# A change to a kernel

A Trainium2 kernel in Tile. Each change is traced through the code before it is run; then its result is given, and at the end why.

## The inputs

From the reference program:

~~~python
D_MODEL = 2048
BATCH = 1
SEQ = 1024
DEPTH = 1
ATTN_HEAD_DIM = 64
ATTN_WIDTH = D_MODEL // 2
ATTN_HEADS = ATTN_WIDTH // ATTN_HEAD_DIM
ATTN_KV_HEADS = ATTN_HEADS // 4
ATTN_GROUP = ATTN_HEADS // ATTN_KV_HEADS
ATTN_KV_COLS = ATTN_KV_HEADS * ATTN_HEAD_DIM
WINDOW = 128
BLOCK = 128
HALO = -(-WINDOW // BLOCK)
N_BUCKETS = 32
MAX_DISTANCE = 128
RET_WIDTH = D_MODEL - ATTN_WIDTH
RET_HEADS = 8
RET_VAL_DIM = RET_WIDTH // RET_HEADS
RET_KEY_DIM = RET_VAL_DIM // 2
RET_QK_COLS = RET_HEADS * RET_KEY_DIM
CHUNK = 128
ROPE_BASE = 10000.0
MIX_WIDTH = ATTN_WIDTH + RET_WIDTH
SPLIT_SIZES = (ATTN_WIDTH, ATTN_KV_COLS, ATTN_KV_COLS, ATTN_WIDTH,
               RET_QK_COLS, RET_QK_COLS, RET_WIDTH, RET_WIDTH)
IN_WIDTH = sum(SPLIT_SIZES)
EPS = 1e-6
kernel_name = 'hymba_swa_retention_block'
_drawn_inputs = setup_inputs
def setup_inputs(seed: int = 0) -> dict:
    key = jax.random.key(seed)
    ks = jax.random.split(key, 12)
    f32 = jnp.float32
    x = jax.random.normal(ks[0], (BATCH, SEQ, D_MODEL), f32)
    norm_w = 1.0 + 0.02 * jax.random.normal(ks[1], (DEPTH, D_MODEL), f32)
    w_in = jax.random.normal(ks[2], (DEPTH, D_MODEL, IN_WIDTH), f32) * D_MODEL ** -0.5
    attn_sink = 0.5 * jax.random.normal(ks[3], (DEPTH, ATTN_HEADS), f32)
    rel_bias = 0.1 * jax.random.normal(ks[4], (N_BUCKETS, ATTN_HEADS), f32)
    attn_out_norm_w = 1.0 + 0.02 * jax.random.normal(ks[5], (DEPTH, ATTN_WIDTH), f32)
    scales = jnp.log(2.0 ** (5.0 + jnp.arange(RET_HEADS, dtype=f32)) - 1.0)
    ret_decay_fwd = scales[None] + 0.05 * jax.random.normal(ks[6], (DEPTH, RET_HEADS), f32)
    ret_decay_bwd = scales[None] + 0.05 * jax.random.normal(ks[7], (DEPTH, RET_HEADS), f32)
    ret_gn_w = 1.0 + 0.02 * jax.random.normal(ks[8], (DEPTH, RET_WIDTH), f32)
    w_out = jax.random.normal(ks[9], (DEPTH, MIX_WIDTH, D_MODEL), f32) * MIX_WIDTH ** -0.5
    final_norm_w = 1.0 + 0.02 * jax.random.normal(ks[10], (D_MODEL,), f32)
    return {'x': x, 'norm_w': norm_w, 'w_in': w_in, 'attn_sink': attn_sink,
            'rel_bias': rel_bias, 'attn_out_norm_w': attn_out_norm_w,
            'ret_decay_fwd': ret_decay_fwd, 'ret_decay_bwd': ret_decay_bwd,
            'ret_gn_w': ret_gn_w, 'w_out': w_out, 'final_norm_w': final_norm_w}
def setup_inputs(seed=0):
    import zlib
    import numpy as np
    out = dict(_drawn_inputs(seed))
    spreads = {}
    factors = {'attn_sink': 8.0, 'attn_out_norm_w': 7.398, 'ret_gn_w': 8.0, 'final_norm_w': 2.863}
    for name, (base, spread) in spreads.items():
        noise = np.random.default_rng([zlib.crc32(name.encode()), seed]).standard_normal(out[name].shape)
        drawn = base * np.exp(spread * noise) if base else spread * noise
        out[name] = __import__('jax').numpy.asarray(drawn.astype(out[name].dtype))
    for name, factor in factors.items():
        out[name] = (out[name] * factor).astype(out[name].dtype)
    return out
~~~

## The kernel

This version passes the check below. Parts that the changes do not touch are left out, as marked.

~~~python
from collections import deque
from contextlib import ExitStack
import concourse.bass as bass
import concourse.tile as tile
from concourse import mybir
from concourse._compat import with_exitstack
from concourse.masks import make_identity
F32 = mybir.dt.float32
F32R = mybir.dt.float32r
AF = mybir.ActivationFunctionType
ALU = mybir.AluOpType
PSUM = bass.MemoryType.PSUM
DRAM = bass.MemoryType.DRAM
S, D, E = 1024, 2048, 5632
NK = D // 128
NT = S // 128
EPS = 1e-6
ATT, RET = 0, 1024
NT2 = 6
STD = [("ka", 0), ("va", 0), ("qa", 0), ("qa", 1), ("qa", 2), ("qa", 3)]
FAST = [("ga", 0), ("qk", 0), ("vr", 0), ("gr", 0), ("qk", 1), ("vr", 1), ("gr", 1), ("ga", 1)]
FAST += [("qk", 2), ("vr", 2), ("gr", 2), ("qk", 3), ("vr", 3), ("gr", 3), ("ga", 2), ("ga", 3)]
ROWS = [0, 1, 8, 9, 2, 3, 10, 11, 12, 13, 4, 5, 14, 15, 6, 7]
NS, NF = len(STD), len(FAST)
W_STD = 8 * NS
W_ALL = W_STD + 4 * NF
@with_exitstack
def hybrid_block(ctx: ExitStack, tc: tile.TileContext, a: dict, out: bass.AP):
    nc = tc.nc
    V, A, G, T, SP = nc.vector, nc.scalar, nc.gpsimd, nc.tensor, nc.sync
    dram = ctx.enter_context(tc.tile_pool(name="dram", bufs=1, space=DRAM))
    gd = dram.tile([2048, S], F32, name="gd")
    md = dram.tile([2048, S], F32, name="md")
    mpd = dram.tile([8, 128, 2, S], F32, name="mpd")
    kd = dram.tile([256, S], F32, name="kd")
    vd = dram.tile([4, 128, 8, 64], F32, name="vd")
    br = dram.tile([16, 512], F32, name="br")
    bd = dram.tile([16, 128, 512], F32, name="bd")
    dd = dram.tile([8, 128, 128], F32, name="dd")
    qdd = dram.tile([4, 128, 2, 128], F32, name="qdd")
    rbd = dram.tile([128, S], F32, name="rbd")
    qsd = dram.tile([8, 2, 128, S], F32, name="qsd")
    cd = dram.tile([28, 128, 512], F32, name="cd")
    xd = dram.tile([16, 128, 512], F32, name="xd")
    yd = dram.tile([NF, 4, 128, 512], F32, name="yd")
    rqk = dram.tile([4, 2, 128, S], F32, name="rqk")
    vrd = dram.tile([4, 128, 8, 256], F32, name="vrd")
    cp = ctx.enter_context(tc.tile_pool(name="const", bufs=1))
    hp = ctx.enter_context(tc.tile_pool(name="h", bufs=1))
    wp = ctx.enter_context(tc.tile_pool(name="w", bufs=1))
    com = ctx.enter_context(tc.tile_pool(name="com", bufs=1))
    ps = ctx.enter_context(tc.tile_pool(name="ps", bufs=1, space=PSUM))
    ph_ctx = ctx.enter_context(ExitStack())
    stp = ph_ctx.enter_context(tc.tile_pool(name="start", bufs=1))
    hT = hp.tile([128, 28, 1024], F32R, name="hT")
    ident = cp.tile([128, 128], F32, name="ident")
    nw = cp.tile([128, NK], F32, name="nw")
    ew = cp.tile([128, 16], F32, name="ew")
    nsink = cp.tile([128, 16], F32, name="nsink")
    sink = cp.tile([128, 16], F32, name="sink")
    kdec = cp.tile([128, 16], F32, name="kdec")
    cdec = cp.tile([128, 16], F32, name="cdec")
    rcol = cp.tile([128, 8], F32, name="rcol")
    mhalf = cp.tile([128, 8], F32, name="mhalf")
    ones = cp.tile([128, 2], F32, name="ones")
    cnt = [0]
    phase = [stp]
    def nm(p):
        cnt[0] += 1
        return f"{p}{cnt[0]}"
    pend, given, serial = deque(), {}, {}
    def out_of(pool, shape, dt, tag, bufs):
        n = given[tag] = given.get(tag, -1) + 1
        last = max((k for k, x in enumerate(pend) if x[2][0] == tag and x[2][1] <= n - bufs), default=-1)
        for _ in range(last + 1):
            pend.popleft()[1]()
        t = pool.tile(shape, dt, tag=tag, name=nm(tag + "_"), bufs=bufs)
        serial[t.name] = (tag, n)
        return t
    def store(dst, src, t, then=None, delay=7):
        def go():
            SP.dma_start(dst, src)
            if then is not None:
                then()
        pend.append((pt[0] + delay, go, serial[t.name]))
    def store_now(dst, src, then=None):
        A.dma_start(dst, src)
        if then is not None:
            then()
    def held(t, bufs):
        tag, n = serial[t.name]
        return t
    def flush(everything=False):
        while pend and (everything or pend[0][0] <= pt[0]):
            pend.popleft()[1]()
    def t2(dt=F32):
        return out_of(com, [128, 512], dt, "t2", NT2)
    def et_(tag):
        return out_of(com, [128, 512], F32, tag, 3 if tag == "e2" else 2)
    def rt(dt):
        return wp.tile([128, 512], dt, tag="r", name=nm("r"), bufs=8)
    def wpair(i):
        return w_high(), w_low()
    def w_high():
        return wp.tile([128, 512], F32R, tag="wh", name=nm("wh"), bufs=3)
    def w_low():
        return wp.tile([128, 512], F32R, tag="wl", name=nm("wl"), bufs=3)
    def small(k, tag, bufs=1):
        return phase[0].tile([128, k], F32, tag=tag, name=nm(tag), bufs=bufs)
    def psum(tag, bufs):
        return ps.tile([128, 512], F32, tag=tag, name=nm("ps" + tag), bufs=bufs)
    def pS():
        return psum("ST", 3)
    def pT():
        return psum("ST", 3)
    def pO():
        return psum("O", 1)
    def pM():
        return [psum("Ma", 2), psum("Ma", 2), psum("Mb", 2), psum("Mb", 2)]
    def tt(eng, o, x, y, op):
        eng.tensor_tensor(o, x, y, op)
    def stt(eng, o, x, s, y, op0, op1):
        eng.scalar_tensor_tensor(o, x, s, y, op0, op1)
    def split(o_hi, o_lo, x, eng=None):
        A.copy(o_hi, x)
        tt(eng or V, o_lo, x, o_hi.bitcast(F32), ALU.subtract)
    def rsqrt_small(v, k, tag, bufs=1):
        y = small(k, tag + "y", bufs)
        t = small(k, tag + "t", bufs)
        tt(G, y, v, mhalf[:, :k], ALU.pow)
        newton(t, v, y)
        return y, t
    def newton(t, v, y):
        tt(V, t, v, y, ALU.mult)
        tt(V, t, t, y, ALU.mult)
        V.tensor_scalar(t, t, -0.5, 1.5, ALU.mult, ALU.add)
# ... lines 137 to 152 left out
    def w_src(i):
        if i >= W_ALL:
            i -= W_ALL
            return a["w_out"][(16 * (i // 16) + ROWS[i % 16] if i < 64 else i) % 64]
        if i >= W_STD:
            return a["w_half"][i - W_STD]
        u, j = divmod(i, 8)
        return a["w_in"][8 * u + (j + 7) % 8 if u == NS - 1 else i]
    def w_load(i):
        if i < n_w[0] and i not in wraw and i not in wsp:
            if i < W_STD:
                r = et_("e11")
            elif i < W_ALL:
                r = rt(F32)
            else:
                r = et_(("e11", "e2", "e12", "e2", "e11", "e12", "e2")[(i - W_ALL) % 7])
            SP.dma_start(r, w_src(i))
            wraw[i] = r
    def w_split(i):
        if i < n_w[0] and i not in wsp:
            hi, lo = wpair(i)
            split(hi, lo, wraw.pop(i), G if i < W_ALL else V)
            wsp[i] = (hi, lo)
    jobs, aux, post = deque(), deque(), deque()
    step = [0]
    done = set()
    def pump(queue, n):
        while queue and n > 0:
            g, wait = queue[0]
            if wait is not None:
                if callable(wait):
                    if not wait():
                        return
                elif step[0] < wait:
                    return
            try:
# ... lines 189 to 226 left out
    def drain(queue, until):
        while until not in done:
            if not queue:
                flush(True)
                if until is None or until in done:
                    return
            g, _ = queue[0]
            try:
                queue[0] = (g, next(g))
            except StopIteration:
                queue.popleft()
    xraw, xrest = {}, {}
    def t4():
        return out_of(stp, [128, 1024], F32, "t4", 5)
    def x_load(k):
        if k < NK:
            xraw[k] = t4()
            if k:
                SP.dma_start(xraw[k], a["xT"][k])
            else:
                for z in range(2):
                    SP.dma_start(xraw[k][:, 512 * z : 512 * z + 512], a["xT"][k][:, 512 * z : 512 * z + 512])
    def hx(k, part, c0, c1):
        if k < 14:
            return hT[:, 2 * k + part, c0:c1]
        z = c0 // 512
        return xrest[k, part, z][:, c0 - 512 * z : c1 - 512 * z]
# ... lines 254 to 270 left out
    def setup():
        make_identity(nc, ident)
        SP.dma_start(ew, a["ew"])
        sb = a["attn_sink"]
        SP.dma_start(sink, bass.AP(tensor=sb.tensor, offset=sb.offset, ap=[[0, 128], [1, 16]]))
        G.memset(mhalf, -0.5)
        V.tensor_scalar(nsink, sink, -1.0, None, ALU.mult)
        yield
# ... lines 279 to 291 left out
    def bias_copies(g):
        yield ready("rows")
        for h in range(4 * g, 4 * g + 4):
            r = t2()
            b0 = br[h : h + 1, 0:512]
            SP.dma_start(r, bass.AP(tensor=b0.tensor, offset=b0.offset, ap=[[0, 128], [1, 512]]))
            yield
            yield
            store(bd[h], r, r, (lambda: done.add(("bias", g))) if h % 4 == 3 else None, 1)
            yield
    def sumsq():
        ssq = small(16, "ssq")
        tiles = {}
# ... lines 305 to 322 left out
        for _ in range(7):
# ... lines 324 to 329 left out
    def decay():
# ... lines 331 to 359 left out
        yield
        A.activation(cdec, lg[:, :16], AF.Exp, scale=128.0)
        V.tensor_scalar(kdec[:, 0:8], lg[:, 0:8], jc[:, 0:1], None, ALU.mult)
        V.tensor_scalar(kdec[:, 8:16], lg[:, 8:16], jc[:, 1:2], None, ALU.mult)
# ... lines 364 to 369 left out
        for h in range(8):
            t = t2()
            o = t[:, 0:128]
            V.tensor_scalar(o, ab[:, 0:128], lg[:, h : h + 1], None, ALU.mult)
            stt(V, o, ab[:, 128:256], lg[:, 8 + h : 9 + h], o, ALU.mult, ALU.add)
            A.activation(o, o, AF.Exp)
            V.tensor_scalar(o, o, 0.125, None, ALU.mult)
            store(dd[h], o, t)
            if h % 2:
                yield
        for p in range(4):
            t = t2()
            o = t[:, 0:256]
            A.activation(o[:, 0:128], ab[:, 256:384], AF.Exp, scale=lg[:, 16 + p : 17 + p])
            A.activation(o[:, 128:256], ab[:, 384:512], AF.Exp, scale=lg[:, 20 + p : 21 + p])
            store(qdd[p], o.rearrange("p (d i) -> p d i", d=2), t, (lambda: done.add("decay")) if p == 3 else None)
            if p % 2:
                yield
    def combine():
        loaded = {}
        def load(j):
            loaded[j] = [t4() for _ in range(2)]
            for y in range(2):
                SP.dma_start(loaded[j][y], a["xT"][4 * y + j])
# ... lines 394 to 408 left out
            def less(p, x, y):
                c = out_of(stp, [128, 512], F32, "crow", 8)
                tt(V, c, x, y, ALU.subtract)
                store(cd[4 * p + j], c, c)
                return c
# ... lines 414 to 423 left out
    def normalise_rest():
        loaded = {}
        for i in range(8 + 2):
# ... lines 427 to 430 left out
            if i >= 2:
                x = loaded.pop(i - 2)
                for z in range(2):
                    y = x[:, 512 * z : 512 * z + 512]
# ... lines 435 to 437 left out
    def k_post(tiles):
        while "rb" not in done:
            yield
        for b, t in enumerate(tiles):
            et, hf = b // 2, b % 2
            stt(V, t, t, 0.125, rb[hf], ALU.mult, ALU.mult)
            store(kd[128 * et : 128 * et + 128, 512 * hf : 512 * hf + 512], t, t)
            yield
    def q_post(i, tiles):
        for b, t in enumerate(tiles):
            et, hf = b // 2, b % 2
            for part in range(2):
                x = t2(F32R)
                if part == 0:
                    A.copy(x, t)
                    hi = x
                else:
                    tt(V, x, t, hi.bitcast(F32), ALU.subtract)
                last = (lambda: done.add(("qa", i))) if b == 3 and part else None
                store(qsd[2 * i + et, part, :, 512 * hf : 512 * hf + 512], x.bitcast(F32), x, last)
            yield
    acc = [None]
    def attn_job(g):
        att = phase[0]
        def k4(dt):
            return att.tile([128, 1024], dt, tag="k4", name=nm("k4_"), bufs=3)
        kh, kl, vs = k4(F32R), k4(F32R), k4(F32R)
        bias, qj, P, PT, st, dg = {}, {}, {}, {}, {}, {}
        def load_bias(h):
            bias[h] = att.tile([128, 384], F32, tag="bias", name=nm("bias"), bufs=3)
            b0 = bd[4 * g + h : 4 * g + h + 1, 0:1, 127:128]
            SP.dma_start(bias[h], bass.AP(tensor=b0.tensor, offset=b0.offset, ap=[[511, 128], [1, 384]]))
        def q_load(b2):
            pr, n = divmod(2 * b2, 8)
            q = att.tile([128, 2, 256], F32R, tag="qj", name=nm("qj"), bufs=2)
            for part in range(2):
                src = qsd[2 * g + pr, part, :, 128 * n : 128 * n + 256]
                SP.dma_start(q[64 * part : 64 * part + 64].bitcast(F32), src.rearrange("(c d) t -> d c t", c=2))
            qj[b2] = q
        load_bias(0)
        load_bias(1)
# ... lines 479 to 483 left out
        for _ in range(4):
            yield
        vr3 = vs3[:, :, 64:128].bitcast(F32)
        for hf in range(2):
            sl = slice(512 * hf, 512 * hf + 512)
            A.copy(kh[:, sl], kl[:, sl].bitcast(F32))
        A.copy(vs3[:, :, 0:64], vr3)
        yield
        for hf in range(2):
            sl = slice(512 * hf, 512 * hf + 512)
            tt(V, kl[:, sl], kl[:, sl].bitcast(F32), kh[:, sl].bitcast(F32), ALU.subtract)
        tt(V, vs3[:, :, 64:128], vr3, vs3[:, :, 0:64].bitcast(F32), ALU.subtract)
        def divide(j):
            b, c = divmod(j, 2)
            d = att.tile([128, 128], F32, tag="dg", name=nm("dg"), bufs=3)
            sums = st[b][1]
            if c == 0:
                V.reciprocal(sums, sums)
            else:
                st.pop(b)
            V.tensor_scalar(d, ident, sums[:, c : c + 1], None, ALU.mult)
            dg[j] = d
        yield
        for t in range(32 + 8):
            if t >= 6 and t % 2 == 0 and (t - 6) // 2 < 16:
                b = (t - 6) // 2
                pr, n = divmod(b, 8)
                m0, m1 = max(n - 1, 0), min(n + 2, 8)
                hi, lo = PT.pop(b)
                o = pO()
                for i in range(m1 - m0):
                    T.matmul(o[:, :256], vs3[:, m0 + i, :], hi[:, i, :, :], start=(i == 0), stop=False)
                    T.matmul(o[:, :256], vs3[:, m0 + i, :], lo[:, i, :, :], start=False, stop=(i == m1 - m0 - 1))
                u = out_of(att, [128, 2, 128], F32, "u", 2)
                A.copy(u.rearrange("p h q -> p (h q)"), o[:, :256])
                last = (lambda: done.add(("attn", g))) if b == 15 else None
                store_now(mpd[2 * g + pr, :, :, 128 * n : 128 * n + 128], u, last)
            if t >= 4 and t - 4 < 32:
                j = t - 4
                b, c = divmod(j, 2)
                pr, n = divmod(b, 8)
                nk = min(n + 2, 8) - max(n - 1, 0)
                x, d = P.pop(j), dg.pop(j)
                p = pT()
                for i in range(nk):
                    c0 = slice(128 * i, 128 * i + 128)
                    T.matmul(p[:, c0], x[:, c0], d, start=(i == 0), stop=True, skip_group_check=True)
                if c == 0:
                    PT[b] = tuple(
                        att.tile([128, 3, 2, 128], F32R, tag=w, name=nm(w), bufs=1) for w in ("PTh", "PTl")
                    )
                hi, lo = PT[b]
                p3 = p.rearrange("p (k q) -> p k q", q=128)[:, :nk, :]
                A.copy(hi[:, :nk, c, :], p3)
                tt(V, lo[:, :nk, c, :], p3, hi[:, :nk, c, :].bitcast(F32), ALU.subtract)
            if t < 32:
                b, c = divmod(t, 2)
                pr, n = divmod(b, 8)
                head = 4 * g + 2 * pr + c
                m0, m1 = max(n - 1, 0), min(n + 2, 8)
                W, k0 = 128 * (m1 - m0), 128 * (m0 - n + 1)
                q = qj[b // 2][:, c, 128 * (n % 2) : 128 * (n % 2) + 128]
                p = pS()
                T.matmul(p[:, :W], q, kh[:, 128 * m0 : 128 * m1], start=True, stop=False)
                T.matmul(p[:, :W], q, kl[:, 128 * m0 : 128 * m1], start=False, stop=True)
                if c == 0:
                    st[b] = tuple(small(2, w, 4) for w in ("nmx", "sums"))
                nmx, sums = st[b]
                x = att.tile([128, 388], F32, tag="P", name=nm("P"), bufs=4)
                V.tensor_copy(x[:, W : W + 1], nsink[:, head : head + 1])
                P[t] = x
                V.tensor_tensor_reduce(
                    x[:, :W], p[:, :W], bias[2 * pr + c][:, k0 : k0 + W], -1.0, nsink[:, head : head + 1],
                    ALU.add, ALU.min, nmx[:, c : c + 1],
                )
                A.activation(
                    x[:, : W + 1], x[:, : W + 1], AF.Exp, bias=nmx[:, c : c + 1], scale=-1.0, accum_out=sums[:, c : c + 1]
                )
                if t in (4, 16):
                    load_bias(2 if t == 4 else 3)
                if t % 4 == 1 and t + 3 < 32:
                    q_load(t // 4 + 1)
            if t >= 2 and t - 2 < 32:
                divide(t - 2)
            yield
    def attn_sum(g):
        for _ in range(3):
            yield
        for kk in (2 * g, 2 * g + 1):
            for hf in range(2):
                sl = slice(512 * hf, 512 * hf + 512)
                x, y = t2(), t2()
                for part, z in ((0, x), (1, y)):
                    SP.dma_start(z, mpd[kk, 64 * part : 64 * part + 64, :, sl].rearrange("d h t -> (d h) t"))
                for _ in range(5):
                    yield
                tt(V, x, x, y, ALU.add)
                last = (lambda: done.add(("sum", g))) if kk % 2 and hf else None
                store(md[128 * kk : 128 * kk + 128, sl], x, x, last)
                if kk:
                    A.activation(y, x, AF.Square)
                    tt(G, acc[0][:, sl], acc[0][:, sl], y, ALU.add)
                else:
                    A.activation(acc[0][:, sl], x, AF.Square)
                yield
    def attn_norm():
        v = small(8, "anv")
        p = pS()
        for t in range(8):
            T.matmul(
                p[:, 2 * t : 2 * t + 2], acc[0][:, 128 * t : 128 * t + 128], ones,
                start=(t == 0), stop=True, skip_group_check=True,
            )
        V.tensor_scalar(v, p[:, 0:16].rearrange("p (t z) -> p t z", z=2)[:, :, 0], 1.0 / 1024, EPS, ALU.mult, ALU.add)
        y, t = rsqrt_small(v, 8, "an")
        tt(V, y, y, t, ALU.mult)
        for _ in range(5):
            yield
        rA = phase[0].tile([128, 1024], F32, tag="k4", name="rA", bufs=3)
        col_to_rows(y, [rA[:, 0:512], rA[:, 512:1024]])
        SP.dma_start(rbd, rA)
        done.add("attn_norm")
        yield
    def ret_job(p):
        rp = phase[0]
        def r4(tag):
            return rp.tile([128, 1024], F32, tag=tag, name=nm(tag), bufs=1)
        rq, rk = r4("rq"), r4("rk")
        vt = rp.tile([128, 8, 256], F32, tag="vt", name=nm("vt"))
        SP.dma_start(rk, rqk[p, 1])
        SP.dma_start(rq, rqk[p, 0])
        SP.dma_start(vt, vrd[p])
        dt = rp.tile([128, 2, 128], F32, tag="dt", name=nm("dt"))
        SP.dma_start(dt, dd[2 * p : 2 * p + 2].rearrange("h j i -> j h i"))
        qd = rp.tile([128, 2, 128], F32, tag="qd", name=nm("qd"))
        SP.dma_start(qd, qdd[p])
        yield
        yield
        kT, SD, ST, QS, O = {}, {}, {}, {}, {}
        kcol = kdec.rearrange("p (d h) -> p h d", d=2)[:, 2 * p : 2 * p + 2, :]
        def k_tr(h):
            q = pT()
            for c in range(4):
                T.transpose(q[:, 128 * c : 128 * c + 128], rk[:, 512 * h + 128 * c : 512 * h + 128 * c + 128], ident)
            kT[h] = r4("kT")
            dst = kT[h].rearrange("p (c a d x) -> p c a d x", c=4, a=2, d=2)
            src = q.rearrange("p (c a x) -> p c a x", c=4, a=2)
            for ah in range(2):
                for d in range(2):
                    A.activation(dst[:, :, ah, d, :], src[:, :, ah, :], AF.Copy, scale=kcol[:, ah, d : d + 1])
        def s_t(ah, h):
            q = pS()
            for c in range(4):
                sl = slice(512 * h + 128 * c, 512 * h + 128 * c + 128)
                T.matmul(
                    q[:, 128 * c : 128 * c + 128], rk[64 * ah : 64 * ah + 64, sl], rq[64 * ah : 64 * ah + 64, sl],
                    start=(c == 0), stop=True, skip_group_check=True,
                )
            sd = rp.tile([128, 4, 128], F32, tag="sd", name=nm("sd"), bufs=2)
            tt(V, sd, q.rearrange("p (c i) -> p c i", c=4), dt[:, ah : ah + 1, :].to_broadcast([128, 4, 128]), ALU.mult)
            SD[ah, h] = sd
        def vsl(c8, ah):
            return vt[:, c8, 128 * ah : 128 * ah + 128]
        def kv(ah, h):
            q = pS()
            k4 = kT[h].rearrange("p (c a x) -> p c a x", c=4, a=2)
            for c in range(4):
                T.matmul(
                    q[:, 128 * c : 128 * c + 128], k4[:, c, ah, :], vsl(4 * h + c, ah),
                    start=(c == 0), stop=True, skip_group_check=True,
                )
            if h == 0:
                ST[ah] = r4(f"ST{ah}")
                G.memset(ST[ah][0:64, 0:128], 0.0)
                G.memset(ST[ah][64:128, 896:1024], 0.0)
# ... lines 659 to 674 left out
        def q_dec(ah, h):
            x = rp.tile([128, 512], F32, tag="qs", name=nm("qs"))
            src = rq[64 * ah : 64 * ah + 64, 512 * h : 512 * h + 512].rearrange("p (c i) -> p c i", c=4)
            for d in range(2):
                tt(G if d else V, x[64 * d : 64 * d + 64, :].rearrange("p (c i) -> p c i", c=4), src,
                   qd[64 * ah : 64 * ah + 64, d : d + 1, :].to_broadcast([64, 4, 128]), ALU.mult)
            QS[ah, h] = x
        def o_mm(ah, h, part):
# ... lines 683 to 685 left out
            for c in (0, 1) if part == 0 else (2, 3):
                n = 4 * h + c
                T.matmul(o[:, 128 * c : 128 * c + 128], SD[ah, h][:, c, :], vsl(n, ah),
                         start=(c == 0), stop=False, skip_group_check=True)
                T.matmul(o[:, 128 * c : 128 * c + 128], QS[ah, h][:, 128 * c : 128 * c + 128],
                         ST[ah][:, 128 * n : 128 * n + 128], start=False, stop=True, skip_group_check=True)
            if part == 1:
                stats = small(24, "bst", 2)
                mv = small(8, "bmv", 2)
                on = rp.tile([128, 4, 128], F32, tag="on", name=nm("on"), bufs=2)
# ... lines 696 to 705 left out
        def o_fin(ah, h):
            on, mv2, v, y = O[ah, h]
            t = small(4, "bnt", 2)
            newton(t, v, y)
            tt(V, y, y, t, ALU.mult)
            stt(V, t, mv2[:, :, 0], -1.0, y, ALU.mult, ALU.mult)
            O[ah, h] = (on, t, y)
        def o_norm(ah, h):
            on, t, y = O[ah, h]
            for c in range(4):
                A.activation(on[:, c, :], on[:, c, :], AF.Identity, bias=t[:, c : c + 1], scale=y[:, c : c + 1])
            assert ("gr", p) in done
            e0 = RET + 128 * (2 * p + ah)
            so = t2()
            SP.dma_start(so, gd[e0 : e0 + 128, 512 * h : 512 * h + 512])
            O[ah, h] = (on, so)
        def o_tr(ah, h):
            on, so = O.pop((ah, h))
            q = pT()
            for c in range(4):
                T.transpose(q[:, 128 * c : 128 * c + 128], on[:, c, :], ident)
            e0 = RET + 128 * (2 * p + ah)
            tt(V, so, q, so, ALU.mult)
            last = (lambda: done.add(("ret", p))) if (ah, h) == (1, 1) else None
            store(md[e0 : e0 + 128, 512 * h : 512 * h + 512], so, so, last)
        for todo in (
# ... lines 732 to 742 left out
            ((o_mm, 0, 0, 1),),
            ((s_t, 1, 0), (q_dec, 0, 1)),
            (),
            ((o_fin, 0, 0),),
            ((o_norm, 0, 0), (o_mm, 0, 1, 0)),
            ((o_mm, 0, 1, 1),),
            ((q_dec, 1, 0), (s_t, 1, 1)),
            ((o_tr, 0, 0),),
            ((o_fin, 0, 1),),
            ((o_norm, 0, 1), (o_mm, 1, 0, 0)),
            ((o_mm, 1, 0, 1),),
            ((q_dec, 1, 1),),
            ((o_tr, 0, 1),),
            ((o_fin, 1, 0),),
            ((o_norm, 1, 0), (o_mm, 1, 1, 0)),
            ((o_mm, 1, 1, 1),),
            (),
            ((o_tr, 1, 0),),
            ((o_fin, 1, 1),),
            ((o_norm, 1, 1),),
            (),
            (),
            ((o_tr, 1, 1),),
        ):
            for f, *args in todo:
                f(*args)
            yield
    omix = {}
    def orow(kk, hf, part):
        sl = slice(512 * part, 512 * part + 512)
        if hf == 0:
            n = ROWS.index(kk)
            return hT[:, 16 + n if n < 12 else n - 12, sl]
        return hT[:, 4 + kk, sl] if kk < 12 else omix[kk][part]
    def mixed_row(kk, hf):
        sl = slice(512 * hf, 512 * hf + 512)
        r = t2()
        SP.dma_start(r, md[128 * kk : 128 * kk + 128, sl])
        if kk < 8:
            g, n = t2(), t2()
            SP.dma_start(g, gd[128 * kk : 128 * kk + 128, sl])
            SP.dma_start(n, rbd[:, sl])
            for _ in range(5):
                yield
            tt(G, g, g, n, ALU.mult)
            tt(G, r, r, g, ALU.mult)
            yield
            yield
        for _ in range(3):
            yield
        if hf and kk >= 12:
            omix[kk] = (rt(F32R), rt(F32R))
        c = ew[:, kk : kk + 1]
        A.activation(orow(kk, hf, 0), r, AF.Copy, scale=c)
        yield
        yield
        stt(V, orow(kk, hf, 1), r, c, orow(kk, hf, 0).bitcast(F32), ALU.mult, ALU.subtract)
        done.add(("mix", kk, hf))
        yield
    def evac(u, b, p, st):
        kind, i = STD[u]
        hf = b % 2
        d = t2()
        if kind == "va":
            for z in range(2):
                c = rcol[:, 2 * b + z : 2 * b + z + 1]
                dz, pz = d[:, 256 * z : 256 * z + 256], p[:, 256 * z : 256 * z + 256]
                if b % 2 == 0:
                    V.tensor_scalar(dz, pz, c, None, ALU.mult)
                else:
                    A.activation(dz, pz, AF.Copy, scale=c)
            for z in range(2):
                store(
                    vd[:, :, 2 * b + z, :].rearrange("g p d -> p g d"),
                    d[:, 256 * z : 256 * z + 256].rearrange("p (g d) -> p g d", g=4), d,
                )
        elif kind == "ka":
            (V.tensor_copy if b % 2 else A.copy)(d, p)
        else:
            tt(V, d, p, rb[hf], ALU.mult)
        st.append(d)
    staged = {}
    def c_load(ph, r):
        staged[r] = t2()
        SP.dma_start(staged[r], xd[r] if ph else cd[r])
    def c_split(r):
        x = held(staged.pop(r), NT2)
        hi = hT[:, r, 0:512]
        A.copy(hi, x)
        return lambda: tt(V, hT[:, r, 512:1024], x, hi.bitcast(F32), ALU.subtract)
    SP.dma_start(nw, a["nw"])
    w_load(0)
# ... lines 835 to 852 left out
    def ready(*names):
        return lambda: all(n in done for n in names)
    def attention(g):
        if g == 1:
            pace[0] = 2.6
        yield ready(("qa", g), ("bias", g), "att")
        yield from attn_job(g)
    def after(gen, *names):
        yield ready(*names)
        assert all(n in done for n in names), names
        yield from gen
    for g in range(4):
        jobs.append((attention(g), None))
    jobs.append((after(attn_norm(), ("sum", 3)), None))
    raws, sums, ready_w, banks, outs = {}, {}, {}, {}, {}
    def raw_room(q, which):
        if q < NF:
            for x in which:
                raws[q, x] = rt(F32)
    def raw_load(q, x):
        if q < NF:
            SP.dma_start(raws[q, x], a["w_fast"][q, x])
    def prep_sums(q, part):
        if not 0 <= q < NF:
            return
        eng = G
        if part == 0:
            sums[q] = rt(F32)
            tt(eng, raws[q, 0], raws[q, 0], raws[q, 2], ALU.subtract)
            tt(eng, sums[q], raws[q, 3], raws[q, 0], ALU.subtract)
        elif part == 1:
            tt(eng, raws[q, 2], raws[q, 2], raws[q, 3], ALU.add)
        else:
            tt(eng, sums[q], raws[q, 1], sums[q], ALU.subtract)
    def prep(q, p):
        src = {0: 0, 1: 1, 3: 2, 4: 0, 5: 3}.get(p)
        src = sums[q] if src is None else raws[q, src]
        hi, lo = wpair(q)
        split(hi, lo, src, G)
        ready_w[q, p] = (hi, lo)
    def multiply(q, p, between):
        if p in (0, 1, 3):
            banks[q, "abc"[(0, 1, 3).index(p)]] = psum("Ma" if p == 0 else "Mb", 2)
        bank = banks[q, {0: "a", 2: "a", 4: "a", 5: "a", 1: "b", 3: "c", 6: "c"}[p]]
        wh, wl = ready_w.pop((q, p))
        for j in range(4):
            ws = slice(128 * j, 128 * j + 128)
            hh, hl = hT[:, 4 * p + j, 0:512], hT[:, 4 * p + j, 512:1024]
            T.matmul(bank, wh[:, ws], hh, start=(j == 0 and p in (0, 1, 3)), stop=False, skip_group_check=True)
            T.matmul(bank, wh[:, ws], hl, start=False, stop=False, skip_group_check=True)
            T.matmul(bank, wl[:, ws], hh, start=False, stop=(j == 3), skip_group_check=True)
            if j == 1:
                between()
            point()
    later, slot = deque(), [0]
    def lag(n, f):
        later.append((slot[0] + n, f))
    def run_later(everything=False):
        for _ in range(len(later)):
            at, f = later.popleft()
            if everything or at <= slot[0]:
                f()
            else:
                later.append((at, f))
    def quarter(b):
        return et_(("e11", "e12", "e2", "e2")[b])
    def partial(q, b):
        if (q, b) not in outs:
            outs[q, b] = quarter(b)
        return outs[q, b]
    def collect(q, p):
        ba, bb, bc = (banks.get((q, c)) for c in "abc")
        def take(b, bank):
            A.copy(partial(q, b), bank)
        def more(b, bank):
            tt(V, outs[q, b], bank, outs[q, b], ALU.add)
            deliver(q, b)
# ... lines 930 to 944 left out
    def deliver(q, b):
        t = outs.pop((q, b))
        if b == 2:
            store_now(yd[q, b], t)
        else:
            store(yd[q, b], t, t, None, 12)
    slots = []
# ... lines 952 to 955 left out
    LAST = NF - 1
# ... lines 957 to 966 left out
        for _ in range(6):
# ... lines 968 to 970 left out
        for hf in range(2):
# ... lines 972 to 1001 left out
    for u, (kind, i) in enumerate(STD):
# ... lines 1003 to 1005 left out
        st = []
        last_u = u == NS - 1
        for pos in range(NK):
# ... lines 1009 to 1017 left out
            if last_u and pos == 0:
# ... lines 1019 to 1021 left out
                phase[0] = ph_ctx.enter_context(tc.tile_pool(name="att", bufs=1, reuse_waits="tile"))
                acc[0] = phase[0].tile([128, 1024], F32, tag="acc", name="acc")
# ... lines 1024 to 1029 left out
            if last_u and pos == 2:
                rowq.append((rows_in(), None))
            if last_u and pos == 7:
                raw_room(0, (2, 0, 3, 1))
                for x in (0, 2, 3, 1):
                    raw_load(0, x)
            elif last_u and pos == 13:
                prep_sums(0, 0)
                prep_sums(0, 1)
            elif last_u and pos in (12, 14):
                prep(*slots[pos // 2 - 6])
            wh, wl = wsp[wi]
            first, last = pos == 0, pos == NK - 1
            for b in range(4):
                p = plain[b]
                if kind == "va":
                    for z in range(2):
# ... lines 1047 to 1049 left out
                        po = p[:, 256 * z : 256 * z + 256]
                        T.matmul(po, hh, wh[:, ws], start=first and z == 0, stop=False, skip_group_check=True)
                        T.matmul(po, hh, wl[:, ws], start=False, stop=False, skip_group_check=True)
                        T.matmul(po, hl, wh[:, ws], start=False, stop=last, skip_group_check=True)
                else:
                    et, hf = b // 2, b % 2
                    ws = slice(256 * kk + 128 * et, 256 * kk + 128 * et + 128)
                    hh, hl = hx(k, 0, 512 * hf, 512 * hf + 512), hx(k, 1, 512 * hf, 512 * hf + 512)
                    T.matmul(p, wh[:, ws], hh, start=first, stop=False)
                    T.matmul(p, wh[:, ws], hl, start=False, stop=False)
                    T.matmul(p, wl[:, ws], hh, start=False, stop=last)
                if last:
                    if u >= 1:
                        drain(aux, "rb")
                    evac(u, b, p, st)
                point()
            if kk == 1:
                del wsp[wi]
        if kind == "ka":
            post.append((k_post(st), None))
        elif kind == "qa":
            post.append((q_post(i, st), None))
    def retention(p):
        yield ready(("qk", p), ("vr", p), "ret")
        yield from ret_job(p)
    step[0] = 16 * NS
    old, coming = deque(), deque()
    for n, (q, p) in enumerate(slots):
        slot[0] = n
        if p == 0 and q:
            prep_sums(q, 0)
        elif p == 6:
            prep_sums(q + 1, 1)
        elif p == (3 if q == LAST else 4):
            prep_sums(q, 2)
        if p == 2:
# ... lines 1086 to 1088 left out
            if q == 0:
                raw_load(1, 2)
        elif p == 5:
            raw_load(q + 2, 2)
        elif p == 3:
            raw_room(q + 1, (1,))
            raw_load(q + 1, 1)
        def between():
            if n + 2 < len(slots):
                prep(*slots[n + 2])
            run_later()
        if not q:
            for r in range(4 * p, 4 * p + 4):
                drain(rowq, ("row", r))
        multiply(q, p, between)
        collect(q, p)
        for _ in range(2):
            if old and old[0][0] <= n:
                lag(1, c_split(old.popleft()[1]))
            if coming:
                r = coming.popleft()
                c_load(1, r)
                old.append((n + 1, r))
        if q == NF - 1 and p < 4:
            coming.extend(4 * p + j for j in range(4))
        if (q, p) == (LAST, 4):
            n_w[0] = W_ALL
            w_load(W_STD)
            w_load(W_STD + 1)
        elif (q, p) == (LAST, 6):
            w_split(W_STD)
    run_later(True)
    while old or coming:
        if old:
            c_split(old.popleft()[1])()
        if coming:
            r = coming.popleft()
            c_load(1, r)
            old.append((0, r))
    def mixer():
        for hf in range(2):
            order = ROWS if hf == 0 else range(16)
            for n in range(0, 16, 2):
                pair = order[n : n + 2]
                need = ("ga", pair[0] // 2) if pair[0] < 8 else ("ret", (pair[0] - 8) // 2)
                yield ready(need)
                drain(post if pair[0] < 8 else jobs, need)
                two = [mixed_row(kk, hf) for kk in pair]
                if hf == 0 and n >= 10:
                    for _ in zip(*two):
                        yield
                    for g in two:
                        yield from g
                else:
                    for g in two:
                        yield from g
    for u, (kind, i) in enumerate(FAST):
        if u == 2:
            drain(jobs, ("attn", 3))
            drain(aux, ("sum", 3))
            drain(jobs, "attn_norm")
            flush(True)
            ph_ctx.close()
            phase[0] = ph_ctx.enter_context(tc.tile_pool(name="ret", bufs=1, reuse_waits="tile"))
            done.add("ret")
            pace[0], apace[0] = 2.9, 2.2
            for g in range(4):
                jobs.append((retention(g), None))
# ... lines 1157 to 1160 left out
        tiles = []
        for w in range(4):
# ... lines 1163 to 1166 left out
            w_load(wi + 2)
            wh, wl = wsp.pop(wi)
            for b in range(4):
                et, hf = b // 2, b % 2
# ... lines 1171 to 1187 left out
        if kind in ("ga", "gr"):
            post.append((gate_post(kind, i, tiles), None))
        elif kind == "qk":
            post.append((rope_post(i, tiles), None))
        else:
            post.append((value_post(i, tiles), None))
    apace[0] = 1.1
    def wrow(k, part):
        return hT[:, 16 + k if k < 12 else k - 12, 512 * part : 512 * part + 512]
    base = 16 * NS + 8 * NF
    outp = None
    for hf in range(2):
        ys = []
        for cb in range(4):
# ... lines 1202 to 1205 left out
            for k in range(NK):
# ... lines 1207 to 1213 left out
                if un == 0:
                    drain(aux, ("mix", kk, 0))
                elif un == 4:
                    drain(aux, ("mix", kk, 1))
                if un == 0 and k == 14:
                    ph_ctx.close()
                    outp = phase[0] = ph_ctx.enter_context(tc.tile_pool(name="outp", bufs=1, reuse_waits="tile"))
                    fw = outp.tile([128, D], F32, name="fw")
                    s_ = a["final_norm_w"]
                    SP.dma_start(fw, bass.AP(tensor=s_.tensor, offset=s_.offset, ap=[[0, 128], [1, D]]))
                wh, wl = wsp.pop(wi)
                mhs, mls = orow(kk, hf, 0), orow(kk, hf, 1)
                for b in range(4):
# ... lines 1227 to 1231 left out
                    if k == NK - 1:
                        evac_out(nc, a, outp, ys, hf, cb, b, p, nm, t2)
                    point()
                if un >= 4 and un <= 6:
                    i0 = 16 * (un - 4) + k
                    if i0 % 3 == 0 and i0 // 3 < 16:
                        kk = i0 // 3
                        r = t2()
                        SP.dma_start(r, a["w_out"][48 + kk])
                        split(wrow(kk, 0), wrow(kk, 1), r, G)
# ... lines 1242 to 1259 left out
def evac_out(nc, a, outp, ys, hf, cb, b, p, nm, t2):
    if cb == 0:
        y = outp.tile([128, D], F32, tag="y", name=nm("y"), bufs=4)
        q = outp.tile([128, 4], F32, tag="yq", name=nm("yq"), bufs=8)
        ys.append((y, q))
    y, q = ys[b]
    r = t2()
    tok = 512 * hf + 128 * b
    sl = slice(512 * cb, 512 * cb + 512)
    nc.sync.dma_start(r, a["x"][tok : tok + 128, sl])
    nc.vector.tensor_tensor(y[:, sl], p, r, ALU.add)
    nc.scalar.activation(r, y[:, sl], AF.Square, accum_out=q[:, cb : cb + 1])
def finish_out(nc, ys, which, fw, out, hf, rsqrt_small, small):
    V = nc.vector
# ... lines 1274 to 1286 left out
def finish_last(nc, a, outp, yq, p, fw, out, rsqrt_small, small, nm, t2):
    V, A = nc.vector, nc.scalar
# ... lines 1289 to 1296 left out
        sl = slice(512 * cb, 512 * cb + 512)
# ... lines 1298 to 1300 left out
        sl, c = slice(1536 + 256 * z, 1792 + 256 * z), slice(256 * z, 256 * z + 256)
        V.tensor_tensor(y[:, sl], p[:, c], r[:, c], ALU.add)
        nc.scalar.activation(r[:, c], y[:, sl], AF.Square, accum_out=h[:, z : z + 1])
    sl = slice(1536, 2048)
# ... lines 1305 to 1310 left out
        sl = slice(512 * cb, 512 * cb + 512)
# ... lines 1312 to 1319 left out
    first = np.array([12, 16, 23, 32, 46, 64, 91])
# ... lines 1321 to 1351 left out
    qa, ka, va, ga, qr, kr, vr, gr = 0, 1024, 1280, 1536, 2560, 3072, 3584, 4608
    def columns(kind, n):
        if kind == "qk":
            return np.concatenate([w[:, qr + 128 * n : qr + 128 * n + 128], w[:, kr + 128 * n : kr + 128 * n + 128]], axis=1)
        c0 = {"qa": qa, "ka": ka, "va": va, "ga": ga, "vr": vr, "gr": gr}[kind] + 256 * n
        c = w[:, c0 : c0 + 256]
        return c[:, paired(256)] if kind == "ga" else c
    def paired(n):
        return np.arange(n).reshape(-1, 2, 64).transpose(0, 2, 1).reshape(-1)
# ... lines 1361 to 1385 left out
def kernel(**inputs):
# ... lines 1387 to 1391 left out
    for name, v in _layout(inputs).items():
        v = np.ascontiguousarray(v)
        arrays["in_" + name] = v
        args[name] = nc.dram_tensor("in_" + name, v.shape, mybir.dt.from_np(v.dtype), kind="ExternalInput").ap()
    out = nc.dram_tensor("out_0", (S, D), F32, kind="ExternalOutput").ap()
# ... lines 1397 to 1401 left out
~~~

## The check

Each version is built for the chip and then run in the instruction-level simulator with its race detector on. The run must end, and the outputs must be finite and agree with the reference within bounds. A version can fail by a data race, a semaphore race, a deadlock, NaN or inf, wrong values, a read of memory that it has not written, or a refusal by the build. The simulator fills memory that was never written with NaN and refuses most reads of bytes that still belong to an earlier tile. Tile gives a tile its slot at its first write; tiles of one tag take their slots in the order in which the code first writes them, while other ready work may be reordered; a deadlock over slots is found when the kernel is built. The race detector takes semaphore waits and drains, with what follows from them, as order. Queue order serves between TensorE's matmuls and transposes, except in the row-tile case below; on another engine it does not order a compute instruction's write after an earlier compute instruction's read, whatever the distance. It also counts as data races, when nothing orders them, two engines on one PSUM bank and 32-partition quadrant, reads included; two matmuls from different row tiles of one tiling mode into one bank and quadrant; and two Pool instructions in which different Q7 cores both read or both write the same 16 partitions, the cores being counted from each operand's start partition. A wait on an engine's compute instruction covers its earlier compute instructions. Most reads of SBUF or PSUM bytes last written under another tensor's name are refused, padding included.

## Change 1, to the kernel above

~~~diff
--- before.py
+++ after.py
@@ -17,6 +17,7 @@
 EPS = 1e-6
 ATT, RET = 0, 1024
 NT2 = 6
+LAGS = (8, 5, 3)
 STD = [("ka", 0), ("va", 0), ("qa", 0), ("qa", 1), ("qa", 2), ("qa", 3)]
 FAST = [("ga", 0), ("qk", 0), ("vr", 0), ("gr", 0), ("qk", 1), ("vr", 1), ("gr", 1), ("ga", 1)]
 FAST += [("qk", 2), ("vr", 2), ("gr", 2), ("qk", 3), ("vr", 3), ("gr", 3), ("ga", 2), ("ga", 3)]
@@ -462,7 +463,7 @@
         def k4(dt):
             return att.tile([128, 1024], dt, tag="k4", name=nm("k4_"), bufs=3)
         kh, kl, vs = k4(F32R), k4(F32R), k4(F32R)
-        bias, qj, P, PT, st, dg = {}, {}, {}, {}, {}, {}
+        bias, qj, P, PT, st = {}, {}, {}, {}, {}
         def load_bias(h):
             bias[h] = att.tile([128, 384], F32, tag="bias", name=nm("bias"), bufs=3)
             b0 = bd[4 * g + h : 4 * g + h + 1, 0:1, 127:128]
@@ -493,16 +494,14 @@
             sl = slice(512 * hf, 512 * hf + 512)
             tt(V, kl[:, sl], kl[:, sl].bitcast(F32), kh[:, sl].bitcast(F32), ALU.subtract)
         tt(V, vs3[:, :, 64:128], vr3, vs3[:, :, 0:64].bitcast(F32), ALU.subtract)
-        def divide(j):
-            b, c = divmod(j, 2)
-            d = att.tile([128, 128], F32, tag="dg", name=nm("dg"), bufs=3)
-            sums = st[b][1]
-            if c == 0:
-                V.reciprocal(sums, sums)
-            else:
-                st.pop(b)
-            V.tensor_scalar(d, ident, sums[:, c : c + 1], None, ALU.mult)
-            dg[j] = d
+        def normalise(b):
+            n = b % 8
+            W = 128 * (min(n + 2, 8) - max(n - 1, 0))
+            sums = st.pop(b)[1]
+            V.reciprocal(sums, sums)
+            x, y = P[2 * b], P[2 * b + 1]
+            V.tensor_scalar(x[:, :W], x[:, :W], sums[:, 0:1], None, ALU.mult)
+            A.activation(y[:, :W], y[:, :W], AF.Copy, scale=sums[:, 1:2])
         yield
         for t in range(32 + 8):
             if t >= 6 and t % 2 == 0 and (t - 6) // 2 < 16:
@@ -523,11 +522,11 @@
                 b, c = divmod(j, 2)
                 pr, n = divmod(b, 8)
                 nk = min(n + 2, 8) - max(n - 1, 0)
-                x, d = P.pop(j), dg.pop(j)
+                x = P.pop(j)
                 p = pT()
                 for i in range(nk):
                     c0 = slice(128 * i, 128 * i + 128)
-                    T.matmul(p[:, c0], x[:, c0], d, start=(i == 0), stop=True, skip_group_check=True)
+                    T.transpose(p[:, c0], x[:, c0], ident)
                 if c == 0:
                     PT[b] = tuple(
                         att.tile([128, 3, 2, 128], F32R, tag=w, name=nm(w), bufs=1) for w in ("PTh", "PTl")
@@ -559,12 +558,14 @@
                 A.activation(
                     x[:, : W + 1], x[:, : W + 1], AF.Exp, bias=nmx[:, c : c + 1], scale=-1.0, accum_out=sums[:, c : c + 1]
                 )
+                if c == 0 and b:
+                    normalise(b - 1)
                 if t in (4, 16):
                     load_bias(2 if t == 4 else 3)
                 if t % 4 == 1 and t + 3 < 32:
                     q_load(t // 4 + 1)
-            if t >= 2 and t - 2 < 32:
-                divide(t - 2)
+            if t == 32:
+                normalise(15)
             yield
     def attn_sum(g):
         for _ in range(3):
@@ -604,21 +605,35 @@
         SP.dma_start(rbd, rA)
         done.add("attn_norm")
         yield
+    fetched = {}
     def ret_job(p):
         rp = phase[0]
         def r4(tag):
             return rp.tile([128, 1024], F32, tag=tag, name=nm(tag), bufs=1)
-        rq, rk = r4("rq"), r4("rk")
-        vt = rp.tile([128, 8, 256], F32, tag="vt", name=nm("vt"))
-        SP.dma_start(rk, rqk[p, 1])
-        SP.dma_start(rq, rqk[p, 0])
-        SP.dma_start(vt, vrd[p])
-        dt = rp.tile([128, 2, 128], F32, tag="dt", name=nm("dt"))
-        SP.dma_start(dt, dd[2 * p : 2 * p + 2].rearrange("h j i -> j h i"))
-        qd = rp.tile([128, 2, 128], F32, tag="qd", name=nm("qd"))
-        SP.dma_start(qd, qdd[p])
-        yield
-        yield
+        def fetch(p, which):
+            t = fetched.setdefault(p, {})
+            if which in t:
+                return
+            if which == "rk":
+                t["rk"], t["rq"] = r4("rk"), r4("rq")
+                SP.dma_start(t["rk"], rqk[p, 1])
+                SP.dma_start(t["rq"], rqk[p, 0])
+                t["dt"] = rp.tile([128, 2, 128], F32, tag="dt", name=nm("dt"))
+                SP.dma_start(t["dt"], dd[2 * p : 2 * p + 2].rearrange("h j i -> j h i"))
+                t["qd"] = rp.tile([128, 2, 128], F32, tag="qd", name=nm("qd"))
+                SP.dma_start(t["qd"], qdd[p])
+            else:
+                t["vt"] = rp.tile([128, 8, 256], F32, tag="vt", name=nm("vt"))
+                SP.dma_start(t["vt"], vrd[p])
+        if "vt" not in fetched.get(p, {}):
+            fetch(p, "rk")
+            fetch(p, "vt")
+            for _ in range(4):
+                yield
+        rk, rq, dt, qd, vt = (fetched[p][x] for x in ("rk", "rq", "dt", "qd", "vt"))
+        def ahead(which):
+            if p < 3 and ("qk", p + 1) in done and (which == "rk" or ("vr", p + 1) in done):
+                fetch(p + 1, which)
         kT, SD, ST, QS, O = {}, {}, {}, {}, {}
         kcol = kdec.rearrange("p (d h) -> p h d", d=2)[:, 2 * p : 2 * p + 2, :]
         def k_tr(h):
@@ -752,11 +767,11 @@
             ((o_norm, 0, 1), (o_mm, 1, 0, 0)),
             ((o_mm, 1, 0, 1),),
             ((q_dec, 1, 1),),
-            ((o_tr, 0, 1),),
+            ((o_tr, 0, 1), (ahead, "rk")),
             ((o_fin, 1, 0),),
             ((o_norm, 1, 0), (o_mm, 1, 1, 0)),
             ((o_mm, 1, 1, 1),),
-            (),
+            ((ahead, "vt"),),
             ((o_tr, 1, 0),),
             ((o_fin, 1, 1),),
             ((o_norm, 1, 1),),
@@ -774,30 +789,39 @@
             n = ROWS.index(kk)
             return hT[:, 16 + n if n < 12 else n - 12, sl]
         return hT[:, 4 + kk, sl] if kk < 12 else omix[kk][part]
-    def mixed_row(kk, hf):
+    def mixed_row(kk, hf, buf):
         sl = slice(512 * hf, 512 * hf + 512)
-        r = t2()
+        r = buf()
         SP.dma_start(r, md[128 * kk : 128 * kk + 128, sl])
         if kk < 8:
-            g, n = t2(), t2()
+            g, n = buf(), buf()
             SP.dma_start(g, gd[128 * kk : 128 * kk + 128, sl])
             SP.dma_start(n, rbd[:, sl])
-            for _ in range(5):
+            for _ in range(LAGS[0]):
                 yield
             tt(G, g, g, n, ALU.mult)
             tt(G, r, r, g, ALU.mult)
-            yield
-            yield
-        for _ in range(3):
+        for _ in range(LAGS[1]):
             yield
         if hf and kk >= 12:
             omix[kk] = (rt(F32R), rt(F32R))
         c = ew[:, kk : kk + 1]
         A.activation(orow(kk, hf, 0), r, AF.Copy, scale=c)
-        yield
-        yield
+        for _ in range(LAGS[2]):
+            yield
         stt(V, orow(kk, hf, 1), r, c, orow(kk, hf, 0).bitcast(F32), ALU.mult, ALU.subtract)
         done.add(("mix", kk, hf))
+    def mixed_pair(pair, hf):
+        first = mixed_row(pair[0], hf, t2)
+        second = mixed_row(pair[1], hf, lambda: rt(F32))
+        for _ in range(3):
+            if next(first, 0) is None:
+                yield
+        while True:
+            x, y = next(first, 0), next(second, 0)
+            if x == y == 0:
+                break
+            yield
         yield
     def evac(u, b, p, st):
         kind, i = STD[u]
@@ -1133,15 +1157,7 @@
                 need = ("ga", pair[0] // 2) if pair[0] < 8 else ("ret", (pair[0] - 8) // 2)
                 yield ready(need)
                 drain(post if pair[0] < 8 else jobs, need)
-                two = [mixed_row(kk, hf) for kk in pair]
-                if hf == 0 and n >= 10:
-                    for _ in zip(*two):
-                        yield
-                    for g in two:
-                        yield from g
-                else:
-                    for g in two:
-                        yield from g
+                yield from mixed_pair(pair, hf)
     for u, (kind, i) in enumerate(FAST):
         if u == 2:
             drain(jobs, ("attn", 3))
~~~

### Trace

1. Hunks in order.
 - `LAGS = (8, 5, 3)`: yield counts only.
 - `attn_job`: `dg` and tag "dg" go. `divide(j)` becomes `normalise(b)`, which scales the "P" tiles in place on V and A. The matmul by a scaled diagonal becomes `T.transpose(..., ident)` into tag "ST".
 - `normalise` is called at even t from 2 to 30, and at t == 32.
 - `ret_job`: loads move into `fetch`, with tags rk, rq, dt, qd, vt and one buffer each. The dict `fetched` is new, and `ahead` calls enter two rows of the schedule.
 - `mixed_row` gains `buf`. `mixed_pair` interleaves two rows, the first on "t2" and the second on `rt(F32)`, tag "r", bufs=8 in `wp`.
 - `mixer` calls `mixed_pair` for every pair.

2. `normalise` timing. At t=2, `st[1]` is made, then `normalise(0)` pops `st[0]` and reads `P[0]` and `P[1]`. The pop of `P[0]` comes at t=4 (j=0). Middle: at t=16, `normalise(7)` uses P[14] and P[15], while that same trip has already popped P[12]. Last: at t=32, `normalise(15)` uses P[30] and P[31] after the pop of P[28]; they are popped at t=34 and t=35. Both `sums` columns were written by `accum_out` at t=2b and t=2b+1, before the reciprocal. Every needed row is present and scaled before its transpose.

3. Slots there. "P" has 4 buffers. P[t] is first written in trip t after the transposes of P[t-4], which stand earlier in the same trip. `st` tiles have 4 buffers, with two generations live. No shortage.

4. Operands. W in `normalise` comes from `n = b % 8`, the same n as `divmod(b, 8)`, so 256 or 384 columns, which matches nk·128. `A.activation(..., AF.Copy, scale=sums[:, 1:2])` has a per-partition pointer scale, as in `k_tr`. The fp32 transpose into an F32 bank through `ident` has the form of `k_tr` too. Could several transposes in one bank spoil each other through `has_written`? The Trainium skill's PSUM page says `first_mm` clears bits and not data, and that packed transposes are fine because nothing accumulates. Each block here is written once. Numerically, (P·1/s) transposed equals the old P.T @ diag(1/s) up to rounding.

5. `ahead("rk")` for p+1. The last printed reads of rk, rq and dt in job p are `(s_t, 1, 1)` and, for rq and qd, `(q_dec, 1, 1)`. The latter is one row before `((o_tr, 0, 1), (ahead, "rk"))`. The left-out rows precede all of these. The new tile's first write therefore only waits on instructions already emitted.

6. `ahead("vt")` follows `((o_mm, 1, 1, 1),)`, the last user of `vsl`. Could vt be fetched and rk not? That needs ("qk", p+1) absent at the first call, with both names present four yields later. Then `"vt" not in fetched` is false and `fetched[p]["rk"]` fails. Since qk and vr belong to different FAST units, this looks unlikely; `rope_post`, `value_post` and `pump` are partly left out, so it stays open but weak.

7. `mixed_pair` mechanics. `next(first, 0)` returns None on a yield and 0 at the end, so the loop stops when both are 0. `done.add` runs for each row before its generator ends. The row arithmetic is unchanged.

8. Tag "r" in the mixer, hf=0. The second row takes one buffer (kk ≥ 8) or three (kk < 8) from 8. Its output goes to `hT`, so these are transient and are freed by its own `stt`. FAST weights use the tag too, but are also transient.

9. Tag "r", hf=1, kk ≥ 12. `orow` returns `omix[kk][part]`, and `omix[kk] = (rt(F32R), rt(F32R))`. Rows 12 to 15 give 4·2 = 8 tiles, which is the whole tag. Before the change the input r came from `t2()`, so 8 fitted exactly. Now the order `range(16)` gives the pairs (12,13) and (14,15), whose second rows 13 and 15 put their input in "r".

10. First writes in order for these rows, with the first row three yields ahead:
 - #0 r13 (DMA)
 - #1 omix12 high, #2 omix12 low
 - #3, #4 omix13
 - #5 r15 (DMA)
 - #6, #7 omix14
 - #8, #9 omix15

 A small shift in this interleaving changes the numbers and not the set.

11. Occupancy at the end. #0 is released by row 13's `stt`, so #8 can take that slot for `A.activation(orow(15, 1, 0), r, ...)`. Then the live tiles are #1, #2, #3, #4, #6, #7 and #8, seven omix tiles, plus #5, which is r15: eight. #9 gets its slot at its first write, `stt(V, orow(15, 1, 1), r, c, orow(15, 1, 0)..., ...)`. That same instruction is the last reader of r15, so #5 cannot be released before it. Nine tiles are needed in eight slots.

12. Can an omix tile be released first? They are read in the hf=1 output pass, for each of the four column blocks, for the first three of them through `mhs, mls = orow(kk, hf, 0), orow(kk, hf, 1)`. `drain(aux, ("mix", kk, 1))` at `un == 4` forces all rows to be emitted during the first of these column blocks. omix12 is read again in the three later blocks, whose matmuls stand in TensorE's queue behind the first block's matmuls that read `omix[15][1]`. MATMULs run in program order. The low half of row 15 waits for a slot, the slot waits for a later matmul, and that matmul stands behind one which needs the low half. The cycle is closed on every schedule. The matmul lines are partly left out, but the printed `mhs, mls` line sits inside both the cb and k loops.

13. Weighing. The attention rewrite and the early fetches close, apart from the weak KeyError path of step 6. The "r" tag is oversubscribed by one in row 15 of the second half whatever the pace. The forecast is a slot deadlock found when the kernel is built.

Verdict before the run: it deadlocks (chance of passing: 4 in 100).

### Result

The version deadlocked.

~~~text
DeadlockException: Deadlock detected!
Tile r2575_12839 (needed by I-12856, InstTensorScalarPtr from kernel.py::124) is waiting for a slot of tag 'r' of pool 'w' (bufs=8); all of that tag's slots are held by r2543_12718, r2544_12719, r2552_12756, r2553_12757, r2565_12802, r2569_12819, r2570_12820, r2574_12838.
Tile t2_2757_13809 (needed by I-13810, InstDMACopy from kernel.py::1285) is waiting for a slot of tag 't2' of pool 'com' (bufs=6); all of that tag's slots are held by t2_2687_13457, t2_2690_13466, t2_2693_13475, t2_2696_13484, t2_2755_13795, t2_2756_13802.
Tile e2_2782_13926 (needed by I-13927, InstDMACopy from kernel.py::170) is waiting for a slot of tag 'e2' of pool 'com' (bufs=3); all of that tag's slots are held by e2_2750_13768, e2_2765_13828, e2_2772_13868.
Tile e11_2785_13944 (needed by I-13945, InstDMACopy from kernel.py::170) is waiting for a slot of tag 'e11' of pool 'com' (bufs=2); all of that tag's slots are held by e11_2754_13790, e11_2775_13886.
Tile wh2763_13824 (needed by I-13826, InstTensorCopy from kernel.py::126) is waiting for a slot of tag 'wh' of pool 'w' (bufs=3); all of that tag's slots are held by wh2679_13428, wh2748_13764, wh2752_13786.
Tile psMa2759_13820 (needed by I-13830, InstMatmult from kernel.py::1245) is waiting for a slot of tag 'Ma' of pool 'ps' (bufs=2); all of that tag's slots are held by psMa2616_13080, psMa2617_13081.
Tile psMb2761_13822 (needed by I-13836, InstMatmult from kernel.py::1245) is waiting for a slot of tag 'Mb' of pool 'ps' (bufs=2); all of that tag's slots are held by psMb2618_13082, psMb2619_13083.
Tile e12_2792_13984 (needed by I-13985, InstDMACopy from kernel.py::170) is waiting for a slot of tag 'e12' of pool 'com' (bufs=2); all of that tag's slots are held by e12_2768_13846, e12_2778_13904.
If the tiles on a line above must be live at the same time, raise bufs= for their tag or give some of them another tag.
  line 1413, in kernel: with tile.TileContext(nc) as tc:
~~~

## Trying a fix

Steps 9 to 11 found it. `r2575_12839`, needed by I-12856 (`InstTensorScalarPtr`), is row 15's low half; `r2565_12802` is its input. With seven `omix` tiles they fill the 8 buffers. Rows 13 and 15 of the second half need an input tile outside tag "r".

~~~diff
--- before.py
+++ after.py
@@ -814,5 +814,5 @@
     def mixed_pair(pair, hf):
         first = mixed_row(pair[0], hf, t2)
-        second = mixed_row(pair[1], hf, lambda: rt(F32))
+        second = mixed_row(pair[1], hf, t2 if hf and pair[0] >= 12 else lambda: rt(F32))
         for _ in range(3):
             if next(first, 0) is None:
~~~

The eight `omix` tiles again fit the 8 buffers of "r". Rows 12 to 15 load no `g` or `n`, so a pair holds only two of the six "t2" buffers, and its last readers do not wait for the output pass. The other lines of the message wait behind the same stalled matmuls. The remaining risk is what the build failure hid: the race check of the new attention scaling, the early fetches and the longer hold of "t2" tiles across interleaved yields. Chance of passing: 85 in 100.

The patched version passed the check.

The patch cures the fault: the whole version passes the check, though it was not run on a chip. It gives up tag "r" for the second inputs of two pairs. "Rows 13 and 15" need it, says the cause, but row 13's input frees its buffer at its own `stt`, with room to spare; only row 15's had to move. "They fill the 8 buffers" is loose too: `r2575_12839` holds none.

## Why change 1 failed

The rule that decides the case is in the code: `bufs=8` for tag "r", with a slot given to a tile at its first write. In the second half the `omix` tiles of rows 12 to 15 need all eight slots and stay live, because each later column block reads them again. Row 15's input was a ninth tile in the tag, and its last reader was the instruction that first writes the eighth `omix` tile.

Before the change, `r = t2()` kept every row's input out of the tag, so the eight tiles fitted exactly. The patched line takes `t2` again for these two pairs.

On a chip. The build stops while the instructions are being ordered, so no program exists and nothing reaches a chip.

The trace in hindsight. The forecast was right, and steps 9 to 11 decided it.

Step 12 is false in one link: "stand in TensorE's queue behind". While the build is still ordering instructions, the blockage it prints is over banks: the later block's first matmuls wait for slots of tags "Ma" and "Mb". The cycle closes either way. Step 12 also rested on left-out matmul lines, as it said.

Step 6's doubt, vt fetched ahead without rk, is settled by the message. The deadlock is raised when the `with tile.TileContext(nc) as tc:` block is left, after the kernel's Python has run to its end, and a KeyError in `ret_job` would have come earlier. The patched version keeps those lines and built too. The other recounted steps, 2, 3, 5 and 10, hold.

To carry over. When a transient tile is moved into a tag that long-lived tiles also use, count the long-lived set at its fullest, then add every transient tile that cannot be released before the last long-lived tile is first written. A tile whose last reader is that very write is one of them.
